# A change to a kernel

A Trainium2 kernel in raw Bass for eight cores. Each change is traced through the code before it is run; then its result is given, and at the end why.

## The inputs

From the reference program:

~~~python
D_MODEL = 1024
BATCH = 8
SEQ = 2048
DEPTH = 1
DEC_BATCH = 128
DEC_SEQ = 8
EPS = 1e-5
W_MIX = D_MODEL
W_CONV = W_MIX // 2
W_SSM = W_MIX - W_CONV
CONV_W = 3
SSM_H = 16
N_GROUPS = W_SSM // SSM_H
STATE_P = 64
D_FF = ((8 * D_MODEL // 3 + 255) // 256) * 256
def setup_inputs(seed: int = 0) -> dict:
    key = jax.random.key(seed)
    ks = jax.random.split(key, 26)
    nrm = jax.random.normal
    lam_im_base = math.pi * jnp.arange(STATE_P, dtype=jnp.float32)
    return {
        'x_prompt': nrm(ks[0], (BATCH, SEQ, D_MODEL), jnp.float32),
        'x_sample': nrm(ks[1], (DEC_BATCH, DEC_SEQ, D_MODEL), jnp.float32),
        'cache_conv': nrm(ks[2], (DEPTH, DEC_BATCH, CONV_W - 1, W_CONV), jnp.float32),
        'state_ssm_re': 0.5 * nrm(ks[3], (DEPTH, DEC_BATCH, N_GROUPS, STATE_P), jnp.float32),
        'state_ssm_im': 0.5 * nrm(ks[4], (DEPTH, DEC_BATCH, N_GROUPS, STATE_P), jnp.float32),
        'norm_mix': 1.0 + 0.02 * nrm(ks[5], (DEPTH, D_MODEL), jnp.float32),
        'w_in': nrm(ks[6], (DEPTH, D_MODEL, 3 * W_CONV + W_SSM), jnp.float32) * D_MODEL ** -0.5,
        'conv_w': nrm(ks[7], (DEPTH, CONV_W, W_CONV), jnp.float32) * CONV_W ** -0.5,
        'ssm_lam_re': -0.5 + 0.01 * nrm(ks[8], (DEPTH, N_GROUPS, STATE_P), jnp.float32),
        'ssm_lam_im': lam_im_base + 0.01 * nrm(ks[9], (DEPTH, N_GROUPS, STATE_P), jnp.float32),
        'ssm_log_dt': jax.random.uniform(ks[10], (DEPTH, N_GROUPS), jnp.float32,
                                         minval=math.log(1e-3), maxval=math.log(1e-1)),
        'ssm_b_re': nrm(ks[11], (DEPTH, N_GROUPS, STATE_P, SSM_H), jnp.float32) * (2 * SSM_H) ** -0.5,
        'ssm_b_im': nrm(ks[12], (DEPTH, N_GROUPS, STATE_P, SSM_H), jnp.float32) * (2 * SSM_H) ** -0.5,
        'ssm_c_re': nrm(ks[13], (DEPTH, N_GROUPS, SSM_H, STATE_P), jnp.float32) * STATE_P ** -0.5,
        'ssm_c_im': nrm(ks[14], (DEPTH, N_GROUPS, SSM_H, STATE_P), jnp.float32) * STATE_P ** -0.5,
        'ssm_d': nrm(ks[15], (DEPTH, W_SSM), jnp.float32),
        'w_glu': nrm(ks[16], (DEPTH, W_SSM, W_SSM), jnp.float32) * W_SSM ** -0.5,
        'b_glu': 0.01 * nrm(ks[17], (DEPTH, W_SSM), jnp.float32),
        'w_out': nrm(ks[18], (DEPTH, W_MIX, D_MODEL), jnp.float32) * W_MIX ** -0.5,
        'norm_ffn': 1.0 + 0.02 * nrm(ks[19], (DEPTH, D_MODEL), jnp.float32),
        'w_gate': nrm(ks[20], (DEPTH, D_MODEL, D_FF), jnp.float32) * D_MODEL ** -0.5,
        'w_up': nrm(ks[21], (DEPTH, D_MODEL, D_FF), jnp.float32) * D_MODEL ** -0.5,
        'w_down': nrm(ks[22], (DEPTH, D_FF, D_MODEL), jnp.float32) * D_FF ** -0.5,
        'norm_final': 1.0 + 0.02 * nrm(ks[23], (D_MODEL,), jnp.float32),
    }
~~~

## The kernel

This version passes the check below. Parts that the changes do not touch are left out, as marked.

~~~python
import math
from contextlib import ExitStack
from itertools import cycle
import numpy as np
import concourse.bass as bass
import concourse.mybir as mybir
from concourse.bass_utils import run_bass_kernel_spmd
F32 = mybir.dt.float32
BF16 = mybir.dt.bfloat16
AF = mybir.ActivationFunctionType
ALU = mybir.AluOpType
MUL, ADD, SUB = ALU.mult, ALU.add, ALU.subtract
# ... lines 13 to 18 left out
NTILE = 17
NC_ = 272
NCP = 256
INV2PI = 1.0 / (2.0 * math.pi)
# ... lines 23 to 32 stand in the diff
W_ORDER = [12, 13, 14, 15, 8, 4, 9, 5, 0, 10, 6, 1, 11, 7, 2, 3]
NWI = 6
SLOT = {m: n % NWI for n, m in enumerate(W_ORDER)}
class Sig:
    def __init__(self, sem, at, known):
        self.sem = sem
# ... lines 39 to 41 left out
    def up(self, key, by=1):
        self.n += by
        self.at[key] = self.n
        return by
    def __call__(self, key):
        return self.sem, self.at[key] if self.known else 1
class Banks:
# ... lines 49 to 51 left out
    def turn(self, b, key, sig, by):
        was = self.holder[b]
        self.holder[b] = (sig, by)
        self.of[key] = b
        return [] if was is None else [was[0](was[1])]
# ... lines 57 to 60 left out
def program(counts, known):
    nc = bass.Bass("TRN2", target_bir_lowering=False)
    dt_in = lambda n, s: nc.dram_tensor(n, s, F32, kind="ExternalInput").ap()
# ... lines 64 to 66 left out
    parb_d = dt_in("parb", [128, NPB])
# ... lines 68 to 82 left out
    with ExitStack() as st, nc.allow_non_contiguous_dma(reason="small param layouts"):
# ... lines 84 to 86 left out
        T = lambda name, off, shape, dt=F32: nc.alloc_sbuf_tensor_at(name, list(shape), dt, offset=base + off)
        PSUM = st.enter_context(nc.psum_tensor("PSUM", [128, 8, 512], F32))
        def sig(name):
            return Sig(st.enter_context(nc.semaphore("s_" + name)), counts.setdefault(name, {}), known)
# ... lines 91 to 97 left out
        XR = [T("XR%d" % i, o, [128, D]) for i, o in enumerate((103424, 107520, 111616, 115712, 174848, 178944))]
        X2 = [T("X2_%d" % i, o, [128, D]) for i, o in enumerate(
            (142080, 146176, 87040, 91136, 95232, 99328, 103424, 107520))]
        XN = [T("XN%d" % i, o, [128, D], BF16) for i, o in enumerate((119808, 121856, 158944, 192384))]
        ZR = [T("Z%d" % i, 125184 + i * 4352, [128, 2, 4, NC_], BF16) for i in range(2)]
        IDF = T("IDF", 123904, [128, 2, 128])
        G1B = T("G1B", 125184, [128, D])
        BDR = T("BDR", 125184 + 4096, [128, 16, 32])
        NBDI = T("NBDI", 125184 + 4096 + 2048, [128, 16, 32])
        COS = [T("COS%d" % i, 133888 + i * 8192, [128, 4, NCP]) for i in range(2)]
        SIN = [T("SIN%d" % i, 133888 + i * 8192 + 4096, [128, 4, NCP]) for i in range(2)]
        S1 = T("S1", 150272, [128, 2, 2, NCP])
        S2 = T("S2", 150272 + 4096, [128, 2, 2, NCP])
        S3 = T("S3", 150272 + 8192, [128, 2, 2, NCP])
        PARP = T("PARP", 152320, [128, NPB - NPT])
        WIN = [T("WIN%d" % i, 162560 + i * 2048, [128, 8, 128], BF16) for i in range(NWI)]
# ... lines 114 to 118 left out
        GT = [T("GT%d" % i, 125184 + i * 1024, [128, 436], BF16) for i in range(4)]
        G2B = T("G2B", 69632, [128, D])
        JNK0 = T("JNK0", 67584, [128, D], BF16)
        PB = [T("PB%d" % i, o, [128, 8, 16, 16]) for i, o in enumerate((133888, 142080, 87040, 95232))]
# ... lines 123 to 130 stand in the diff
            t = T(name, q_off[0], [128, n])
            q_off[0] += n * 4
            return t
# ... lines 134 to 140 left out
        bbr, qb, bbi, qd = (qt(n) for n in ("bbr", "qb", "bbi", "qd"))
        PART = mt("PART", [128, NPT])
        PARA = mt("PARA", [128, NPA])
# ... lines 144 to 151 left out
        L9R = mt("L9R", [128, 16, 9])
        L9I = mt("L9I", [128, 16, 9])
# ... lines 154 to 163 left out
        G3B = T("G3B", 191488, [128, D])
        X1R = [T("X1R%d" % i, i * 4096, [128, D]) for i in range(4)]
        YO = [T("YO%d" % i, 16384 + i * 4096, [128, D]) for i in range(3)]
# ... lines 167 to 174 stand in the diff
        STX = [sig("stx%d" % i) for i in range(8)]
        LDX1 = [sig("ldx1_%d" % i) for i in range(4)]
        STY = [sig("sty%d" % i) for i in range(3)]
        STO = sig("sto")
        TR, PJ, BTP, KTM, EP, ES, YP, GL, WO, GU, DN = (
            sig(n) for n in ("tr", "pj", "btp", "ktm", "ep", "es", "yp", "gl", "wo", "gu", "dn"))
        PA, SQ, RT, XTA, UBA, MKA, KTA, TBA, XCA, HAL, CAA, GEL, ZHA, SGA, SLA = (
            sig(n) for n in ("pa", "sq", "rt", "xta", "uba", "mka", "kta", "tba", "xca", "hal", "caa", "gel",
                             "zha", "sga", "sla"))
        PV, RCP, XNV, XTV, VXV, LV, TPV, MXV, ZNV, GTV, X1V, ACV, Y1V, YOV, KTV, TBV = (
            sig(n) for n in ("pv", "rcp", "xnv", "xtv", "vxv", "lv", "tpv", "mxv", "znv", "gtv", "x1v",
                             "acv", "y1v", "yov", "ktv", "tbv"))
        PP, CHP = (sig(n) for n in ("pp", "chp"))
        BK = Banks()
        pt_ = lambda o, n: PART[:, o:o + n]
        pp_ = lambda o, n: PARP[:, o - NPT:o - NPT + n]
        HPI = PARA[:, A_HPI:A_HPI + 1]
        IOTA = PARA[:, A_IOTA:A_IOTA + NCP]
        M_ = [PARA[:, A_M:A_M + 1], PARA[:, A_M + 1:A_M + 2]]
# ... lines 194 to 200 stand in the diff
        pbo = lambda n: PB[n][:, :, :, :].rearrange("p q a h -> p (q a) h")
        b8 = lambda t: w16(t).unsqueeze(1).to_broadcast([128, 8, 16, 16])
        b16 = lambda t: t[:, :].unsqueeze(2).to_broadcast([128, 16, 16])
        h16 = lambda o: pp_(o, 256).rearrange("p (a h) -> p a h", h=16)
        w16 = lambda t: t[:, :].rearrange("p (a h) -> p a h", h=16)
        c4 = lambda o: h16(o).unsqueeze(2).to_broadcast([128, 16, 9, 16])
        l4 = lambda t: t[:, :, :].unsqueeze(3).to_broadcast([128, 16, 9, 16])
# ... lines 208 to 215 left out
        def tensor(e):
            eight = cycle(range(8))
            four = cycle(range(4))
            def tr(ci, t):
                i = t % 4
                e.wait_ge(*XNV((ci, t)))
                if ci == 0 and t == 0:
                    e.wait_ge(*PP("idb"))
                for hh in range(2):
                    b = next(eight)
                    for w in BK.turn(b, ("tr", ci, t, hh), xt_sig(ci, t, hh), (ci, t, hh)):
# ... lines 227 to 238 left out
            def proj(ring, m, q, by, key):
# ... lines 240 to 244 left out
                for w in BK.turn(b, ("pj", m, q), by, key):
# ... lines 246 to 257 left out
            def e_prompt(j):
                e.wait_ge(*MKA((j, 3)))
                e.wait_ge(*ub_sig(j)((j, 4)))
                for k in range(4):
                    for w in BK.turn(4 + k, ("e", j, k), LV, ("s2", j, k // 2)):
# ... lines 263 to 287 left out
            def b_table(j):
                e.wait_ge(*PV("tb1"))
                e.wait_ge(*PP(("idh", 1)))
# ... lines 291 to 301 left out
            def k_table():
# ... lines 303 to 305 left out
                e.wait_ge(*PP("nbd1"))
                e.wait_ge(*PV("cli"))
# ... lines 308 to 314 left out
                mm.then_inc(KTM.sem, KTM.up("kt"))
            def y_out(j, ring):
# ... lines 317 to 322 left out
                for s in range(8):
                    b = next(ring)
                    for w in BK.turn(b, ("y", j, s), GEL, (j, s)):
# ... lines 326 to 336 left out
            def glu(q):
                lo, hi = CH5[q]
                e.wait_ge(*GEL((3, (hi - 1) // NC_)))
                for m in range(4):
                    b = next(eight)
                    for w in BK.turn(b, ("gl", q, m), SGA, (q, m)):
# ... lines 343 to 347 left out
            def w_out(t):
                e.wait_ge(*GTV((last_q(t), 3)))
                for half in range(2):
                    b = next(eight)
                    for w in BK.turn(b, ("wo", t, half), X1V, (t, half)):
# ... lines 353 to 357 left out
            def gate_up(f, q):
# ... lines 359 to 363 left out
                for gi, by in ((0, SLA), (1, ACV)):
                    b = next(eight)
                    for w in BK.turn(b, ("gu", f, q, gi), by, (f, q)):
# ... lines 367 to 371 left out
            def down(t):
# ... lines 373 to 376 left out
                for half in range(2):
                    b = next(eight)
                    for w in BK.turn(b, ("dn", t, half), Y1V, (t, half)):
# ... lines 380 to 386 left out
            for q in range(5):
                for t in range(need_t(q), need_t(min(q + 1, 4))):
                    tr(0, t)
# ... lines 390 to 396 stand in the diff
            for q in range(5):
                cx(0, q)
            k_table()
# ... lines 400 to 431 left out
        def scalar(e):
# ... lines 433 to 439 left out
            def sq0(t):
                e.wait_ge(*LDX[t % 6](("x", t)))
                if t:
                    e.wait_ge(*SQ((0, t - 1)))
                sq(0, t, XR[t % 6][:, :], JNK0[:, :])
            def xt(ci, t, hh):
                b = BK.of["tr", ci, t, hh]
                e.wait_ge(*TR((ci, t, hh)))
                e.copy(out=XT[:, hh * 4:hh * 4 + 4, t * 128:(t + 1) * 128],
                       in_=PSUM[:, b, :].rearrange("p (k c) -> p k c", k=4)).then_inc(XTA.sem, XTA.up((ci, t, hh)))
            def xts(ci, t):
                for hh in range(2):
                    if xt_sig(ci, t, hh) is XTA:
                        xt(ci, t, hh)
# ... lines 454 to 461 left out
            def mask(j, g):
                b = BK.of["bt", j, g]
                e.wait_ge(*BTP((j, g)))
                if (j, g) == (0, 0):
                    e.wait_ge(*PV("tb1"))
# ... lines 467 to 473 stand in the diff
                    pr = 4 * j + k
                    e.activation(out=SIN[j % 2][:, k, :], in_=IOTA, func=AF.Copy, scale=F8[:, pr:pr + 1]).then_inc(
                        TBA.sem, TBA.up(("a", j, k)))
# ... lines 477 to 491 left out
            def halo(j):
# ... lines 493 to 495 left out
                e.mul(out=v[:, 0:2, 0:1], in_=PARA[:, 0:2].unsqueeze(2), mul=0.0).then_inc(HAL.sem, HAL.up(("z", j)))
                e.copy(out=v[:, 0:2, NCP:NC_], in_=CCH[:, j, :, :]).then_inc(HAL.sem, HAL.up(("c", j)))
                e.copy(out=OSC[:, j, :, :], in_=v[:, 8:10, NCP - 1:NC_]).then_inc(HAL.sem, HAL.up(("o", j)))
            def tap(j):
                if j == 0:
                    e.wait_ge(*PV("cli"))
# ... lines 502 to 509 left out
            def z_const(i):
                e.mul(out=ZR[i][:, :, :, 0:1], in_=PARA[:, 0:8].rearrange("p (a b c) -> p a b c", a=2, b=4),
                      mul=0.0).then_inc(ZHA.sem, ZHA.up(("c", i)))
            def z_h0(j):
                if j >= 2:
                    e.wait_ge(*YP((j - 2, 7)))
                e.copy(out=ZR[j % 2][:, :, :, NCP:NC_], in_=H0[:, :, 4 * j:4 * j + 4, :]).then_inc(
                    ZHA.sem, ZHA.up(("h", j)))
# ... lines 518 to 525 left out
            e.dma_start(out=PART[:, :], in_=parb_d[:, 0:NPT]).then_inc(LDPT.sem, LDPT.up(0, 16))
            e.dma_start(out=PARA[:, :], in_=para_d).then_inc(LDPA.sem, LDPA.up(0, 16))
            e.wait_ge(*PP("idf"))
            e.activation(out=ZPO[:, 0, 0:1], in_=idf[:, 0:1], func=AF.Exp).then_inc(PA.sem, PA.up("warm"))
            e.wait_ge(*LDPT(0))
# ... lines 531 to 536 stand in the diff
            e.activation(out=t3(p9[1]), in_=t3(p9[0]), func=AF.Abs).then_inc(PA.sem, PA.up("p91a"))
            e.wait_ge(*PA("p91a"))
# ... lines 539 to 545 stand in the diff
            sq0(3)
            rt(0, 2, 2)
            xts(0, 0)
            xts(0, 1)
            sq0(4)
            sq0(5)
# ... lines 552 to 554 left out
            for t in range(6, 9):
                sq0(t)
# ... lines 557 to 559 left out
            for t in range(9, 12):
                sq0(t)
# ... lines 562 to 565 left out
            for t in range(12, 15):
                sq0(t)
            rt(0, 12, 3)
            for t in range(9, 11):
                xts(0, t)
            ubs(1)
# ... lines 572 to 592 stand in the diff
            e.wait_ge(*KTV("kt"))
            e.wait_ge(*PP("kt0"))
            for k in range(4):
                pq = slice(32 * k, 32 * k + 32)
                for e_ in range(2):
# ... lines 598 to 609 stand in the diff
                    halo(i)
                if 0 < i < 3:
                    angles(i + 1)
                if i == 3:
# ... lines 614 to 618 left out
                if i < 3:
                    xc(i + 1, 0)
                    xc(i + 1, 1)
                    if i:
                        z_h0(i + 1)
# ... lines 624 to 663 left out
        def vector(e):
            def tt(o, a, b, op, key, *after):
                for k in after:
                    e.wait_ge(*PV(k))
                e.tensor_tensor(out=o, in0=a, in1=b, op=op).then_inc(PV.sem, PV.up(key))
            def rnd(o, a, key, *after):
                for k in after:
                    e.wait_ge(*PV(k))
                e.tensor_scalar(out=o, in0=a, scalar1=MAGIC, scalar2=MAGIC, op0=ADD, op1=SUB).then_inc(
                    PV.sem, PV.up(key))
            def less1(o, a, key, *after):
                for k in after:
                    e.wait_ge(*PV(k))
                e.tensor_scalar(out=o, in0=a, scalar1=-1.0, scalar2=None, op0=ADD).then_inc(PV.sem, PV.up(key))
            def quot0(p, lr, li, s0, s1):
                tt(s0, lr, lr, MUL, p + "s0")
                tt(s1, li, li, MUL, p + "s1")
                tt(s0, s0, s1, ADD, p + "s", p + "s1")
                e.wait_ge(*PV(p + "s"))
                e.reciprocal(out=s0, in_=s0).then_inc(PV.sem, PV.up(p + "r"))
            def quot1(p, nr, Li, lr, li, o_r, o_i, s0, s1, *after):
# ... lines 685 to 687 left out
                tt(o_r, o_r, s1, ADD, p + "c", p + "b")
                tt(s1, nr, li, MUL, p + "f", p + "c")
                tt(o_r, o_r, s0, MUL, p + "qr", p + "c")
                tt(o_i, o_i, s1, SUB, p + "g", p + "f")
                tt(o_i, o_i, s0, MUL, p + "qi", p + "g")
# ... lines 693 to 695 left out
            def xn0(t, n=2):
                rcp(0, t, n)
                e.wait_ge(*RCP((0, t)))
                for u in range(t, t + n):
                    if u == 0:
                        e.wait_ge(*LDG1(0))
                    if u >= 4:
                        e.wait_ge(*TR((0, u - 4, 1)))
                    e.scalar_tensor_tensor(out=XN[u % 4][:, :], in0=XR[u % 6][:, :], scalar=RS[0][:, u:u + 1],
                                           in1=G1B[:, :], op0=MUL, op1=MUL).then_inc(XNV.sem, XNV.up((0, u)))
            def xn1(t):
                rcp(1, t, 1)
                e.wait_ge(*RCP((1, t)))
                e.scalar_tensor_tensor(out=XN[t % 4][:, :], in0=X2[t % 8][:, :], scalar=RS[1][:, t:t + 1],
                                       in1=G2B[:, :], op0=MUL, op1=MUL).then_inc(XNV.sem, XNV.up((1, t)))
            def xt(ci, t):
                if xt_sig(ci, t, 1) is XTA:
                    return
                b = BK.of["tr", ci, t, 1]
                e.wait_ge(*TR((ci, t, 1)))
                e.tensor_copy(out=XT[:, 4:8, t * 128:(t + 1) * 128],
                              in_=PSUM[:, b, :].rearrange("p (k c) -> p k c", k=4)).then_inc(
                    XTV.sem, XTV.up((ci, t, 1)))
            def turn(j):
                e.wait_ge(*TBA(("a", j, 3)))
                e.tensor_scalar(out=t3(COS[j % 2]), in0=t3(SIN[j % 2]), scalar1=MAGIC, scalar2=MAGIC, op0=ADD,
                                op1=SUB).then_inc(TBV.sem, TBV.up(("r", j)))
            def unturn(j):
                e.wait_ge(*TBV(("r", j)))
                e.tensor_tensor(out=t3(SIN[j % 2]), in0=t3(SIN[j % 2]), in1=t3(COS[j % 2]), op=SUB).then_inc(
                    TBV.sem, TBV.up(("t", j)))
            def vx(j, q):
                lo, hi = CH5[q]
                b = BK.of["pj", 4 + j, q]
                e.wait_ge(*PJ((4 + j, q)))
                e.wait_ge(*XCA((j, q)))
                if j == 1 and q == 0:
                    e.wait_ge(*TR((0, 16, 1)))
                if j >= 2 and q == 0:
                    e.wait_ge(*HAL(("o", j - 2)))
                e.tensor_tensor(out=flat(VX[j % 2])[:, 2 * NC_ + lo:2 * NC_ + hi], in0=PSUM[:, b, 0:hi - lo],
                                in1=XC[(5 * j + q) % 2][:, 0:hi - lo], op=MUL).then_inc(VXV.sem, VXV.up((j, q)))
            def mix(j, q):
                lo, hi = CH5[q]
                b = BK.of["pj", j, q]
                e.wait_ge(*PJ((j, q)))
                e.tensor_tensor(out=MIX[j][:, lo:hi], in0=PSUM[:, b, 0:hi - lo], in1=caf[j][:, lo:hi],
                                op=MUL).then_inc(MXV.sem, MXV.up((j, q)))
            def taps(j, k):
                vf = flat(VX[j % 2])
                if k == 1:
                    e.wait_ge(*HAL(("c", j)))
                    e.wait_ge(*CAA(j))
                else:
                    e.wait_ge(*TPV((j, 1)))
                e.scalar_tensor_tensor(out=caf[j], in0=vf[:, k * NC_:k * NC_ + 8 * NC_],
                                       scalar=PARA[:, A_CW + 3 * j + k:A_CW + 3 * j + k + 1], in1=caf[j], op0=MUL,
                                       op1=ADD).then_inc(TPV.sem, TPV.up((j, k)))
            def scan_part(j, hk, part):
                c, s, z = COS[j % 2], SIN[j % 2], ZR[j % 2]
                ks = slice(2 * hk, 2 * hk + 2)
                cb = c[:, ks, :].unsqueeze(1).to_broadcast([128, 2, 2, NCP])
                sn = s[:, ks, :].unsqueeze(1).to_broadcast([128, 2, 2, NCP])
                ev = PSUM[:, 4 + 2 * hk:6 + 2 * hk, :].rearrange("p k (r c) -> p r k c", r=2)
                if part == 0:
                    if hk == 0:
                        e.wait_ge(*EP(j))
                        e.wait_ge(*TBA(("sin", j)))
                    e.tensor_tensor(out=f4(S1), in0=ev, in1=cb, op=MUL).then_inc(LV.sem, LV.up(("s1", j, hk)))
                    if j or hk:
                        e.wait_ge(*LV(("p1", j, 0) if hk else ("p1", j - 1, 1)))
                    e.tensor_tensor(out=f4(S2), in0=ev, in1=sn, op=MUL).then_inc(LV.sem, LV.up(("s2", j, hk)))
                if part == 1:
                    e.wait_ge(*LV(("s2", j, hk)))
                    e.tensor_tensor(out=S3[:, 0], in0=S1[:, 0], in1=S2[:, 1], op=ADD).then_inc(
                        LV.sem, LV.up(("a", j, hk)))
                    e.tensor_tensor(out=S3[:, 1], in0=S1[:, 1], in1=S2[:, 0], op=SUB).then_inc(
                        LV.sem, LV.up(("b", j, hk)))
                if part == 2:
                    e.wait_ge(*LV(("b", j, hk)))
                    for ri in range(2):
                        for kk in range(2):
                            pr = 4 * j + 2 * hk + kk
                            e.tensor_tensor_scan(out=S1[:, ri, kk, :], data0=RR[:, pr:pr + 1].to_broadcast([128, NCP]),
                                                 data1=S3[:, ri, kk, :], initial=0.0, op0=MUL, op1=ADD).then_inc(
                                LV.sem, LV.up(("sc" if ri + kk == 2 else (ri, kk), j, hk)))
                if part == 3:
                    e.wait_ge(*LV(("sc", j, hk)))
                    e.tensor_tensor(out=f4(S2), in0=f4(S1), in1=cb, op=MUL).then_inc(LV.sem, LV.up(("cm", j, hk)))
                    e.tensor_tensor(out=f4(S3), in0=f4(S1), in1=sn, op=MUL).then_inc(LV.sem, LV.up(("sm", j, hk)))
                if part == 4:
                    e.wait_ge(*LV(("sm", j, hk)))
                    if hk == 0:
# ... lines 789 to 792 left out
                    two = (((S2, 0), (S3, 1), SUB), ((S3, 0), (S2, 1), ADD))
                    for ri, (a, b, op) in enumerate(two):
                        e.tensor_tensor(out=z[:, ri, ks, 1:NCP], in0=a[0][:, a[1], :, 0:NCP - 1],
                                        in1=b[0][:, b[1], :, 0:NCP - 1], op=op).then_inc(
                            LV.sem, LV.up(("z%d" % ri, j, hk)))
# ... lines 798 to 803 stand in the diff
            e.wait_ge(*PA("dtp"))
            tt(f2(aap), lrp, f2(dtp), MUL, "aap")
            e.scalar_tensor_tensor(out=f2(tup), in0=lip, scalar=INV2PI, in1=f2(dtp), op0=MUL, op1=MUL).then_inc(
                PV.sem, PV.up("tup"))
            e.wait_ge(*LDPA(0))
            tt(t3(p9[0]), u9(tup), i9, MUL, "p90", "tup")
            rnd(t3(p9[1]), t3(p9[0]), "p91r", "p90")
            tt(t3(L9R), u9(aap), i9, MUL, "L9e")
            tt(t3(p9[0]), t3(p9[0]), t3(p9[1]), SUB, "p90s", "p91r")
            e.tensor_scalar(out=f2(inv), in0=f2(tup), scalar1=8.0, scalar2=None, op0=MUL).then_inc(PV.sem, PV.up("inv"))
            rnd(f2(F8), f2(inv), "F8r", "inv")
            tt(f2(F8), f2(inv), f2(F8), SUB, "F8", "F8r")
            e.wait_ge(*PA("p90s"))
            tt(t3(L9I), t3(L9R), t3(p9[0]), MUL, "L9I")
            tt(t3(L9R), t3(L9R), t3(p9[1]), MUL, "L9R", "L9I")
            less1(f2(tup), L9R[:, :, 1], "Pn", "L9R")
            quot1("P", f2(tup), L9I[:, :, 1], lrp, lip, f2(qr), f2(qi), f2(ta), f2(tb), "Pn")
            xn0(0)
            e.wait_ge(*LDPP(0))
            tt(w16(bbr), h16(O_BR), b16(qr), MUL, "d0", "Pqi")
            tt(w16(qb), h16(O_BI), b16(qi), MUL, "d1")
            tt(w16(bbi), h16(O_BI), b16(qr), MUL, "d2")
            tt(w16(qd), h16(O_BR), b16(qi), MUL, "d3")
            tt(f2(bbr), f2(bbr), f2(qb), SUB, "bbr", "d3")
            tt(f2(bbi), f2(bbi), f2(qd), ADD, "bbi")
            xn0(2)
# ... lines 830 to 892 stand in the diff
                    vx(i + 1, 0)
                else:
                    mix(3, 0)
                    mix(3, 1)
                scan_part(i, 1, 2)
                if i < 3:
                    vx(i + 1, 1)
                else:
                    mix(3, 2)
                    mix(3, 3)
                scan_part(i, 1, 3)
                if i < 3:
                    taps(i, 1)
                    vx(i + 1, 2)
                else:
                    mix(3, 4)
                scan_part(i, 1, 4)
                if i < 3:
                    taps(i, 0)
                    vx(i + 1, 3)
            es = PSUM[:, 4:8, 0:128].rearrange("p k (r j b) -> p r j k b", r=2, j=4)
            z4 = lambda ri: ZN[:, ri, :, :].rearrange("p (j k) b -> p j k b", j=4)
            l8 = lambda t: t[:, :, 8].unsqueeze(2).to_broadcast([128, 16, 16])
# ... lines 916 to 919 left out
            for ri, (c0, c1, op) in enumerate(((L9R, L9I, SUB), (L9I, L9R, ADD))):
# ... lines 921 to 927 left out
                for j in range(4):
                    e.tensor_tensor(out=z4(ri)[:, j], in0=z4(ri)[:, j], in1=es[:, ri, j], op=ADD).then_inc(
# ... lines 930 to 937 left out
            e.wait_ge(*LDG2(0))
            for t in range(NTILE):
                x = X2[t % 8]
                e.wait_ge(*LDX2[t % 8](t))
                for half in range(2):
# ... lines 943 to 945 left out
                    e.tensor_tensor(out=xs, in0=PSUM[:, b, :], in1=xs, op=ADD).then_inc(X1V.sem, X1V.up((t, half)))
                if t:
                    xn1(t - 1)
                if t >= 3:
                    xt(1, t - 3)
            xn1(16)
            xt(1, 14)
            xt(1, 15)
            xt(1, 16)
# ... lines 955 to 965 left out
            e.wait_ge(*LDG3(0))
            for t in range(NTILE):
                x = X1R[t % 4]
                e.wait_ge(*LDX1[t % 4](t))
                for half in range(2):
# ... lines 971 to 973 left out
                    e.tensor_tensor(out=xs, in0=PSUM[:, b, :], in1=xs, op=ADD).then_inc(Y1V.sem, Y1V.up((t, half)))
# ... lines 975 to 980 left out
        def gpsimd(e):
            def load_win(n):
                i, m = n % NWI, W_ORDER[n]
                if n >= NWI:
                    e.wait_ge(*PJ((W_ORDER[n - NWI], 4)))
                e.dma_start(out=WIN[i][:, :, :].rearrange("p k c -> p (k c)"), in_=win_d[m]).then_inc(
                    LDW[i].sem, LDW[i].up(m, 16))
# ... lines 988 to 996 left out
            e.memset(idf, 1.0).then_inc(PP.sem, PP.up("idf"))
            e.wait_ge(*PP("idf"))
            e.affine_select(out=idg, in_=idf, pattern=[[-1, 128]], compare_op=ALU.is_equal, fill=0.0, base=0,
                            channel_multiplier=1).then_inc(PP.sem, PP.up("idg"))
            e.wait_ge(*PP("idg"))
            e.tensor_copy(out=IDB[:, :], in_=idg).then_inc(PP.sem, PP.up("idb"))
            for e_ in range(2):
                e.memset(IDH[e_][:, :], 0.0).then_inc(PP.sem, PP.up(("iz", e_)))
            for r in range(2):
                e.memset(TB[r][:, :].bitcast(F32), 0.0).then_inc(PP.sem, PP.up("tz"))
            e.memset(BDR[:, :, :], 0.0).then_inc(PP.sem, PP.up("bd"))
            e.memset(NBDI[:, :, :], 0.0).then_inc(PP.sem, PP.up("nbd"))
            e.wait_ge(*PP("nbd"))
            for e_ in range(2):
                ps = slice(e_ * 64, e_ * 64 + 64)
# ... lines 1012 to 1042 stand in the diff
                ps = slice(e_ * 64, e_ * 64 + 64)
                cs = slice(e_ * 16, e_ * 16 + 16)
                e.tensor_copy(out=CH[ps, :, :, 0, cs], in_=CLR[ps, :, 1:9, :]).then_inc(CHP.sem, CHP.up((0, e_)))
                e.wait_ge(*CHP((0, e_)))
                e.tensor_scalar(out=CH[ps, :, :, 1, cs], in0=CLI[ps, :, 1:9, :], scalar1=-1.0, scalar2=1.0, op0=MUL,
                                op1=MUL).then_inc(CHP.sem, CHP.up("last" if e_ else (1, e_)))
                e.wait_ge(*CHP("last" if e_ else (1, e_)))
            for i in range(4):
                for n in ((10, 11), (12, 13, 14), (15,), ())[i]:
                    load_win(n)
# ... lines 1053 to 1078 left out
            e.wait_ge(*XNV((1, 16)))
# ... lines 1080 to 1086 left out
        def sync(e):
            def load_x(t):
                if t >= 6:
                    e.wait_ge(*XNV((0, t - 6)))
                e.dma_start(out=XR[t % 6][:, :], in_=x_d[t * 128:(t + 1) * 128, :]).then_inc(
                    LDX[t % 6].sem, LDX[t % 6].up(("x", t), 16))
# ... lines 1093 to 1096 left out
                e.dma_start(out=X1R[t % 4][:, :], in_=x1_s[t * 128:(t + 1) * 128, :]).then_inc(
                    LDX1[t % 4].sem, LDX1[t % 4].up(t, 16))
            load_x(0)
            load_x(1)
# ... lines 1101 to 1109 stand in the diff
                LDCC.sem, LDCC.up(0, 16))
            e.wait_ge(*LV(("sm", 3, 1)))
            load_x2(0)
# ... lines 1113 to 1122 left out
            e.dma_start(out=G2B[:, :], in_=g2_d.partition_broadcast(128)).then_inc(LDG2.sem, LDG2.up(0, 16))
            for t in range(2, 8):
                load_x2(t)
            for t in range(NTILE):
# ... lines 1127 to 1129 left out
                if t >= 2 and t + 6 < NTILE:
                    e.wait_ge(*STX[(t - 2) % 8](t - 2))
                    e.wait_ge(*XNV((1, t - 2)))
                    load_x2(t + 6)
            e.wait_ge(*TR((1, 15, 1)))
            e.dma_start(out=G3B[:, :], in_=g3_d.partition_broadcast(128)).then_inc(LDG3.sem, LDG3.up(0, 16))
# ... lines 1136 to 1159 left out
def kernel(x_prompt, x_sample, cache_conv, state_ssm_re, state_ssm_im,
           norm_mix, w_in, conv_w, ssm_lam_re, ssm_lam_im, ssm_log_dt,
           ssm_b_re, ssm_b_im, ssm_c_re, ssm_c_im, ssm_d, w_glu, b_glu, w_out,
           norm_ffn, w_gate, w_up, w_down, norm_final):
    f = lambda a: np.ascontiguousarray(np.asarray(a, dtype=np.float32))
# ... lines 1165 to 1167 left out
    def pl(a):
        a = f(a).reshape((16, 2, 64) + np.shape(a)[3:])
        a = np.moveaxis(a, 0, 2)
        return a.reshape(128, -1)
    ldt = f(ssm_log_dt).reshape(32)
    ld_p = np.broadcast_to(ldt.reshape(16, 2).T[:, None, :], (2, 64, 16)).reshape(128, 16)
    c_p = lambda a: np.transpose(f(a).reshape(1, 32, 16, 64), (0, 1, 3, 2))
    drep = np.zeros((128, 4, 16), np.float32)
    dsk = f(ssm_d).reshape(4, 128)
# ... lines 1177 to 1184 stand in the diff
    e_of = (np.arange(128) // 16) % 2
    par_c[:, A_M] = (e_of == 0)
    par_c[:, A_M + 1] = (e_of == 1)
    par_c[:, A_EPS] = EPS
    par_c[:, A_HPI] = math.pi / 2
    par_c[:, A_IOTA:A_IOTA + NCP] = np.arange(NCP, dtype=np.float32)[None]
    wg = f(w_gate).reshape(8, 128, NF, 128)
    wu = f(w_up).reshape(8, 128, NF, 128)
    wgu = np.transpose(np.stack([wg, wu], axis=0), (3, 2, 0, 1, 4))
    shared = {
        "para": f(par_c), "parb": f(parb),
        "g1": f(norm_mix).reshape(D), "g2": f(norm_ffn).reshape(D), "g3": f(norm_final).reshape(D),
        "win": f(np.transpose(f(w_in).reshape(8, 128, 16, 128), (2, 1, 0, 3))).reshape(16, 128, 1024),
        "wglu": f(w_glu).reshape(4, 128, 512), "wout": f(w_out).reshape(8, 128, D),
        "wgu": f(wgu).reshape(NF, 128, 2048), "wd": f(w_down).reshape(NF, 128, D),
# ... lines 1200 to 1206 left out
    for c in range(NCORES):
        m = dict(shared)
        xx = np.concatenate([np.transpose(xp[c].reshape(NCP, 8, D), (1, 0, 2)),
                             np.transpose(xs[c * 16:(c + 1) * 16], (1, 0, 2))], axis=1)
        m["x"] = f(xx).reshape(NPOS, D)
        h = np.stack([hr[0, c * 16:(c + 1) * 16], hi[0, c * 16:(c + 1) * 16]], axis=0)
        m["h0"] = f(np.transpose(h.reshape(2, 16, 16, 2, 64), (3, 4, 0, 2, 1))).reshape(128, 512)
        m["cch"] = f(np.transpose(cc[0, c * 16:(c + 1) * 16].reshape(16, 2, 4, 128), (3, 2, 1, 0))).reshape(128, 128)
# ... lines 1215 to 1217 left out
    ys = [r["y"].reshape(8, NC_, D) for r in rs]
    y_prompt = np.stack([np.transpose(y[:, :NCP], (1, 0, 2)).reshape(2048, D) for y in ys])
    y_sample = np.concatenate([np.transpose(y[:, NCP:], (1, 0, 2)) for y in ys], axis=0)
    cv = [np.transpose(r["convo"].reshape(128, 4, 2, 17), (3, 2, 1, 0)).reshape(17, 2, 512) for r in rs]
    conv_p = np.stack([v[0] for v in cv]).reshape(1, 8, 2, 512)
    conv_s = np.concatenate([v[1:] for v in cv], axis=0).reshape(1, 128, 2, 512)
    zp = [np.transpose(r["zpo"].reshape(2, 64, 2, 16), (2, 3, 0, 1)).reshape(2, 32, 64) for r in rs]
    re_p = np.stack([z[0] for z in zp]).reshape(1, 8, 32, 64)
    im_p = np.stack([z[1] for z in zp]).reshape(1, 8, 32, 64)
    zn = [np.transpose(r["zno"].reshape(2, 64, 2, 16, 16), (2, 4, 3, 0, 1)).reshape(2, 16, 32, 64) for r in rs]
    re_s = np.concatenate([z[0] for z in zn], axis=0).reshape(1, 128, 32, 64)
    im_s = np.concatenate([z[1] for z in zn], axis=0).reshape(1, 128, 32, 64)
    return (y_prompt.astype(np.float32), y_sample.astype(np.float32), conv_p.astype(np.float32),
            re_p.astype(np.float32), im_p.astype(np.float32), conv_s.astype(np.float32),
            re_s.astype(np.float32), im_s.astype(np.float32))
~~~

## The check

Each version is built for the chip and then run in the instruction-level simulator with its race detector on. The run must end, and the outputs must be finite and agree with the reference within bounds. A version can fail by a data race, a semaphore race, a deadlock, NaN or inf, wrong values, a read of memory that it has not written, or a refusal by the build. The simulator fills memory that was never written with NaN and refuses most reads of bytes that still belong to an earlier tile.

## Change 1, to the kernel above

~~~diff
--- before.py
+++ after.py
@@ -23,10 +23,10 @@
 TWO_PI = 6.2831845
 MAGIC = 12582912.0
 O_LR, O_LI, O_LD = 0, 16, 32
-NPT = 48
-O_BR, O_BI, O_CR, O_CI = 48, 304, 560, 816
-O_DREP = 1072
-NPB = 1136
+O_I9, O_DREP = 48, 64
+NPT = 128
+O_BR, O_BI, O_CR, O_CI = 128, 384, 640, 896
+NPB = 1152
 A_BG, A_CW, A_M, A_EPS, A_HPI, A_IOTA = 0, 4, 16, 18, 19, 20
 NPA = 276
 CH5 = [(lo, min(lo + 436, NPOS)) for lo in range(0, NPOS, 436)]
@@ -123,8 +123,7 @@
         TB = [T("TB%d" % i, o, [128, 4112], BF16) for i, o in enumerate((53248, 183040))]
         CLR = T("CLR", 34816, [128, 16, 9, 16])
         CLI = T("CLI", 34816 + 9216, [128, 16, 9, 16])
-        CLP = T("CLP", 133888, [128, 16, 9, 16])
-        CLQ = T("CLQ", 143104, [128, 16, 9, 16])
+        CLP = T("CLP", 143104, [128, 16, 9, 16])
         q_off = [61472]
         m_off = [199424]
         def qt(name, n=256):
@@ -167,8 +166,8 @@
         JNK = T("JNK", 28672, [128, D], BF16)
         LDX = [sig("ldx%d" % i) for i in range(6)]
         LDX2 = [sig("ldx2_%d" % i) for i in range(8)]
-        LDPT, LDPA, LDG1, LDPP, LDH0, LDCC, LDG2, LDG3 = (
-            sig(n) for n in ("ldpt", "ldpa", "ldg1", "ldpp", "ldh0", "ldcc", "ldg2", "ldg3"))
+        LDPT, LDPA, LDG1, LDPP, LDPC, LDH0, LDCC, LDG2, LDG3 = (
+            sig(n) for n in ("ldpt", "ldpa", "ldg1", "ldpp", "ldpc", "ldh0", "ldcc", "ldg2", "ldg3"))
         LDW = [sig("ldw%d" % i) for i in range(NWI)]
         LDGLU, LDWO, LDWD = sig("ldglu"), sig("ldwo"), sig("ldwd")
         LDGU = [sig("ldgu%d" % i) for i in range(3)]
@@ -194,7 +193,7 @@
         f2 = lambda t: t[:, :]
         t3 = lambda t: t[:, :, :]
         f4 = lambda t: t[:, :, :, :]
-        i9 = IOTA[:, 0:9].unsqueeze(1).to_broadcast([128, 16, 9])
+        i9 = pt_(O_I9, 9).unsqueeze(1).to_broadcast([128, 16, 9])
         u9 = lambda t: t[:, :].unsqueeze(2).to_broadcast([128, 16, 9])
         l8q = lambda t: t[:, :, 0:8].rearrange("p a q -> p q a").unsqueeze(3).to_broadcast([128, 8, 16, 16])
         tbo = lambda r: TB[r][:, 16:].rearrange("p (m c) -> p m c", c=32)[:, :, 0:16]
@@ -390,7 +389,7 @@
                 xt_ready(0, q)
                 for j in range(4):
                     proj(eight, 12 + j, q, ub_sig(j), (j, q))
-                if q == 1:
+                if q == 3:
                     for j in range(4):
                         b_table(j)
             e_prompt(0)
@@ -467,7 +466,8 @@
                 e.copy(out=BLT[:, j, 2 * g:2 * g + 2, :, :].rearrange("p q r s -> p (q r s)"),
                        in_=PSUM[:, b, :]).then_inc(MKA.sem, MKA.up((j, g)))
             def angles(j):
-                e.wait_ge(*PV("clr" if j == 0 else "cli"))
+                if j < 2:
+                    e.wait_ge(*PV("cli" if j else "tb0"))
                 if j >= 2:
                     e.wait_ge(*LV(("sm", j - 2, 1)))
                 for k in range(4):
@@ -531,6 +531,7 @@
             e.activation(out=f2(dtp), in_=pt_(O_LD, 16), func=AF.Exp).then_inc(PA.sem, PA.up("dtp"))
             e.wait_ge(*PV("aap"))
             e.activation(out=f2(RR), in_=f2(aap), func=AF.Exp, scale=8.0).then_inc(PA.sem, PA.up("RR"))
+            sq0(0)
             e.wait_ge(*PV("L9e"))
             e.activation(out=t3(L9R), in_=t3(L9R), func=AF.Exp).then_inc(PA.sem, PA.up("L9R"))
             e.wait_ge(*PV("p90s"))
@@ -539,7 +540,6 @@
             e.activation(out=t3(p9[1]), in_=t3(p9[1]), func=AF.Sin, scale=-TWO_PI, bias=HPI).then_inc(
                 PA.sem, PA.up("p91c"))
             e.activation(out=t3(p9[0]), in_=t3(p9[0]), func=AF.Sin, scale=TWO_PI).then_inc(PA.sem, PA.up("p90s"))
-            sq0(0)
             sq0(1)
             rt(0, 0, 2)
             sq0(2)
@@ -572,21 +572,27 @@
             sq0(15)
             sq0(16)
             rt(0, 15, 2)
-            for j in range(4):
-                for g in range(4):
-                    mask(j, g)
             for t in range(11, 14):
                 xts(0, t)
+            angles(0)
             ubs(2)
             for t in range(14, 17):
                 xts(0, t)
             ubs(3)
-            angles(0)
+            for j in range(4):
+                for g in range(4):
+                    mask(j, g)
             ubs(4)
             sines(0)
-            angles(1)
+            e.wait_ge(*XNV((0, 16)))
+            e.wait_ge(*LDH0(0))
+            z_const(0)
+            z_h0(0)
+            z_const(1)
+            z_h0(1)
             for q in range(5):
                 xc(0, q)
+            angles(1)
             e.wait_ge(*LDCC(0))
             halo(0)
             b = BK.of["kt"]
@@ -598,12 +604,6 @@
                     cs = slice(32 * k + 16 * e_, 32 * k + 16 * e_ + 16)
                     e.activation(out=KT[pq, :, :, cs], in_=kv(b)[pq], func=AF.Copy, scale=M_[e_][pq]).then_inc(
                         KTA.sem, KTA.up("last" if (k, e_) == (3, 1) else (k, e_)))
-            e.wait_ge(*XNV((0, 16)))
-            e.wait_ge(*LDH0(0))
-            z_const(0)
-            z_h0(0)
-            z_const(1)
-            z_h0(1)
             for i in range(4):
                 if i:
                     xc(i, 4)
@@ -798,6 +798,25 @@
                         e.tensor_tensor(out=ZPO[:, ri, 4 * j + 2 * hk:4 * j + 2 * hk + 2],
                                         in0=a[0][:, a[1], :, NCP - 1], in1=b[0][:, b[1], :, NCP - 1],
                                         op=op).then_inc(LV.sem, LV.up(("p%d" % ri, j, hk)))
+            def first_half(i):
+                scan_part(i, 0, 0)
+                vx(i, 4)
+                mix(i - 1, 0)
+                mix(i - 1, 1)
+                scan_part(i, 0, 1)
+                mix(i - 1, 2)
+                scan_part(i, 0, 2)
+                mix(i - 1, 3)
+                mix(i - 1, 4)
+                scan_part(i, 0, 3)
+                if i < 3:
+                    turn(i + 1)
+                if i == 3:
+                    taps(3, 1)
+                    taps(3, 0)
+                scan_part(i, 0, 4)
+                if i < 3:
+                    unturn(i + 1)
             lrp, lip = pt_(O_LR, 16), pt_(O_LI, 16)
             e.wait_ge(*LDPT(0))
             quot0("P", lrp, lip, f2(ta), f2(tb))
@@ -830,63 +849,52 @@
             tt(f4(PB[0]), l8q(L9R), b8(bbr), MUL, "pb0", "bbi")
             xt(0, 1)
             xn0(4)
-            tt(f4(PB[3]), l8q(L9I), b8(bbr), MUL, "pb3")
+            tt(f4(PB[1]), l8q(L9I), b8(bbi), MUL, "pb1")
             xt(0, 3)
             xn0(6, 3)
-            e.wait_ge(*PP("pb1"))
             e.wait_ge(*PP("tz"))
-            tt(tbo(0), pbo(0), pbo(1), SUB, "tb0", "pb0")
+            tt(tbo(0), pbo(0), pbo(1), SUB, "tb0", "pb1")
             xt(0, 5)
+            tt(f4(PB[3]), l8q(L9I), b8(bbr), MUL, "pb3")
             xn0(9, 3)
-            e.wait_ge(*PP("pb2"))
-            tt(tbo(1), pbo(2), pbo(3), ADD, "tb1", "pb3")
             xt(0, 7)
-            tt(f4(CLR), c4(O_CR), l4(L9R), MUL, "clr0")
+            tt(f4(PB[2]), l8q(L9R), b8(bbi), MUL, "pb2")
             xn0(12, 3)
+            tt(tbo(1), pbo(2), pbo(3), ADD, "tb1", "pb2")
             xt(0, 9)
             xt(0, 11)
             xn0(15, 2)
             xt(0, 13)
+            xt(0, 15)
+            e.wait_ge(*LDPC(0))
+            tt(f4(CLR), c4(O_CR), l4(L9R), MUL, "clr0")
+            tt(f4(CLP), c4(O_CI), l4(L9I), MUL, "clp")
             tt(f4(CLI), c4(O_CR), l4(L9I), MUL, "cli0")
-            xt(0, 15)
-            e.wait_ge(*PP("clp"))
-            tt(f4(CLR), f4(CLR), f4(CLP), SUB, "clr", "clr0")
+            tt(f4(CLR), f4(CLR), f4(CLP), SUB, "clr", "clp")
             turn(0)
+            tt(f4(CLP), c4(O_CI), l4(L9R), MUL, "clq", "clr")
             unturn(0)
-            e.wait_ge(*PP("clq"))
-            tt(f4(CLI), f4(CLI), f4(CLQ), ADD, "cli", "cli0")
+            tt(f4(CLI), f4(CLI), f4(CLP), ADD, "cli", "clq")
+            vx(0, 0)
+            scan_part(0, 0, 0)
+            vx(0, 1)
+            scan_part(0, 0, 1)
+            scan_part(0, 0, 2)
+            vx(0, 2)
+            scan_part(0, 0, 3)
+            vx(0, 3)
             turn(1)
+            scan_part(0, 0, 4)
             unturn(1)
-            for q in range(5):
-                vx(0, q)
+            vx(0, 4)
             b = BK.of["kt"]
             e.wait_ge(*KTM("kt"))
             e.tensor_tensor(out=kv(b)[:, :, 0, :], in0=kv(b)[:, :, 0, :],
-                            in1=pp_(O_DREP, 64).rearrange("p (j h) -> p j h", j=4), op=ADD).then_inc(
+                            in1=pt_(O_DREP, 64).rearrange("p (j h) -> p j h", j=4), op=ADD).then_inc(
                 KTV.sem, KTV.up("kt"))
-            e.wait_ge(*KTV("kt"))
             for i in range(4):
-                scan_part(i, 0, 0)
                 if i:
-                    vx(i, 4)
-                    mix(i - 1, 0)
-                    mix(i - 1, 1)
-                scan_part(i, 0, 1)
-                if i:
-                    mix(i - 1, 2)
-                scan_part(i, 0, 2)
-                if i:
-                    mix(i - 1, 3)
-                    mix(i - 1, 4)
-                scan_part(i, 0, 3)
-                if 0 < i < 3:
-                    turn(i + 1)
-                if i == 3:
-                    taps(3, 1)
-                    taps(3, 0)
-                scan_part(i, 0, 4)
-                if 0 < i < 3:
-                    unturn(i + 1)
+                    first_half(i)
                 scan_part(i, 1, 0)
                 scan_part(i, 1, 1)
                 if i < 3:
@@ -1012,31 +1020,29 @@
                 e.tensor_copy(out=IDH[e_][ps, :], in_=idg[ps, :]).then_inc(PP.sem, PP.up(("idh", e_)))
                 e.wait_ge(*PP(("idh", e_)))
             e.wait_ge(*LDX[1](("x", 1)))
-            for n in range(NWI):
+            for n in range(4):
                 load_win(n)
-            e.wait_ge(*PV("bbi"))
-            e.tensor_tensor(out=f4(PB[1]), in0=l8q(L9I), in1=b8(bbi), op=MUL).then_inc(PP.sem, PP.up("pb1"))
-            e.tensor_tensor(out=f4(PB[2]), in0=l8q(L9R), in1=b8(bbi), op=MUL).then_inc(PP.sem, PP.up("pb2"))
+            e.wait_ge(*LDX[4](("x", 16)))
+            load_win(4)
+            load_win(5)
+            e.wait_ge(*XNV((0, 16)))
             for e_ in range(2):
                 ps = slice(e_ * 64, e_ * 64 + 64)
                 cs = slice(e_ * 16, e_ * 16 + 16)
-                e.wait_ge(*PP("nbd%d" % (e_ - 1) if e_ else "pb2"))
+                if e_:
+                    e.wait_ge(*PP("nbd0"))
                 e.tensor_copy(out=BDR[ps, :, cs], in_=w16(bbr)[ps]).then_inc(PP.sem, PP.up("bd%d" % e_))
                 e.wait_ge(*PP("bd%d" % e_))
                 e.tensor_scalar(out=NBDI[ps, :, cs], in0=w16(bbi)[ps], scalar1=-1.0, scalar2=1.0, op0=MUL,
                                 op1=MUL).then_inc(PP.sem, PP.up("nbd%d" % e_))
             e.wait_ge(*PP("nbd1"))
-            e.wait_ge(*PV("tb0"))
-            e.tensor_tensor(out=f4(CLP), in0=c4(O_CI), in1=l4(L9I), op=MUL).then_inc(PP.sem, PP.up("clp"))
-            e.tensor_tensor(out=f4(CLQ), in0=c4(O_CI), in1=l4(L9R), op=MUL).then_inc(PP.sem, PP.up("clq"))
-            for n in range(6, 10):
-                load_win(n)
-            e.wait_ge(*XNV((0, 16)))
             e.memset(KT[:, :, :, :], 0.0).then_inc(PP.sem, PP.up("kt0"))
             e.wait_ge(*TR((0, 15, 1)))
             e.wait_ge(*BTP((3, 3)))
             e.memset(CH[:, :, :, :, :].rearrange("p a b c d -> p (a b c d)").bitcast(F32), 0.0).then_inc(
                 PP.sem, PP.up("ch0"))
+            for n in range(6, 10):
+                load_win(n)
             e.wait_ge(*PP("ch0"))
             e.wait_ge(*PV("cli"))
             for e_ in range(2):
@@ -1101,9 +1107,10 @@
             e.dma_start(out=G1B[:, :], in_=g1_d.partition_broadcast(128)).then_inc(LDG1.sem, LDG1.up(0, 16))
             load_x(2)
             load_x(3)
-            e.dma_start(out=PARP[:, :], in_=parb_d[:, NPT:NPB]).then_inc(LDPP.sem, LDPP.up(0, 16))
+            e.dma_start(out=PARP[:, 0:512], in_=parb_d[:, NPT:O_CR]).then_inc(LDPP.sem, LDPP.up(0, 16))
             for t in range(4, NTILE):
                 load_x(t)
+            e.dma_start(out=PARP[:, 512:1024], in_=parb_d[:, O_CR:NPB]).then_inc(LDPC.sem, LDPC.up(0, 16))
             e.dma_start(out=H0[:, :, :, :].rearrange("p a b c -> p (a b c)"), in_=h0_d).then_inc(
                 LDH0.sem, LDH0.up(0, 16))
             e.dma_start(out=CCH[:, :, :, :].rearrange("p a b c -> p (a b c)"), in_=cch_d).then_inc(
@@ -1177,8 +1184,9 @@
     for h in range(16):
         drep[h::16, :, h] = dsk[:, h::16].T
     parb = np.concatenate([
-        pl(ssm_lam_re), pl(ssm_lam_im), ld_p, pl(ssm_b_re), pl(ssm_b_im), pl(c_p(ssm_c_re)), pl(c_p(ssm_c_im)),
-        drep.reshape(128, 64)], axis=1)
+        pl(ssm_lam_re), pl(ssm_lam_im), ld_p, np.tile(np.arange(16, dtype=np.float32), (128, 1)),
+        drep.reshape(128, 64), pl(ssm_b_re), pl(ssm_b_im), pl(c_p(ssm_c_re)), pl(c_p(ssm_c_im)),
+        ], axis=1)
     par_c = np.zeros((128, NPA), np.float32)
     par_c[:, A_BG:A_BG + 4] = f(b_glu).reshape(4, 128).T
     par_c[:, A_CW:A_CW + 12] = np.transpose(f(conv_w).reshape(3, 4, 128), (2, 1, 0)).reshape(128, 12)
~~~

### Trace

1. The hunks, in order.
 - Constants: `NPT` goes 48 to 128, with I9 and DREP inside PART. B and C start at 128, `NPB` is 1152, and PARP is 1024 words.
 - `CLP` moves to 143104 and `CLQ` goes.
 - New signal `LDPC`.
 - `i9` reads PART at 48.
 - Tensor: `b_table` runs after q == 3.
 - Scalar `angles`: the waits become tb0 for j = 0 and cli for j = 1.
 - Scalar: `sq0(0)` is earlier, masks are later, and `z_const`/`z_h0` for 0 and 1 move ahead of `xc(0, q)` and the kt wait.
 - Vector: the products pb1, pb2, clp and clq arrive from gpsimd. Half of scan 0 runs before kt, and the `KTV` wait goes.
 - Gpsimd: those products go. BDR/NBDI are filled after `XNV((0, 16))`, and weight loads are split and moved.
 - Sync: PARP arrives in two loads.
 - Host: `parb` is reordered.

2. Does the host layout match the constants? The columns are lam_re 0–15, lam_im 16–31, ld 32–47, arange 48–63, drep 64–127, then four blocks of 256 at 128, 384, 640 and 896, ending at 1152. `pp_` subtracts 128, so O_CR maps to 512, where the second load starts. `i9` takes 9 of 16 values. PART is read after `LDPT` by scalar and vector, and `LDPC` is waited on before `clr0`. These agree.

3. Do the vector products have their inputs? tb0 waits for pb1, which follows pb0 on the same in-order counter, and for `PP("tz")`. tb1 waits for pb2, which follows pb3. pb1 and pb2 read bbi with no own wait, but pb0 has waited for bbi. All operands are SBUF fp32, legal for VectorE.

4. Does the new CLP place clash? CLP is 16·9·16·4 = 9216 bytes, 143104–152320. PB1 is 142080–150272, read last by tb0, which completes before tb1's wait on pb2 passes. SIN1 (146176–150272) is written by `angles(1)` after cli, the last reader of CLP. S1 starts at 150272, so its first 2048 bytes are CLP's tail. `scan_part(0, 0, 0)` writes S1 two vector instructions after cli reads CLP, and its printed waits (EP, TBA sin) name nothing after cli. The old order had `turn(1)` and the KTV wait in between. The read precedes the write in one in-order queue; the Trainium skill describes a drain between vector instructions but warns that it is no fence for read-after-write. Whether this write-after-read counts is left open; it is not needed below.

5. Does angles(0) write too early? SIN0 is 137984–142080, inside PB0 (133888–142080). The last reader of PB0 is tb0, and `angles(0)` waits for tb0. CLP no longer lies there. That write is ordered.

6. Can the moved masks block the machine? Tensor runs q = 0..3, then `b_table`, then q = 4. Scalar runs ubs(2), xts 14–16, ubs(3), masks, ubs(4), which is the same order. Mask (0,0) waits for tb1, and vector reaches tb1 without needing a mask. `load_win(4)` waits for x 16, whose load needs XNV of tile 10, which needs no weight from slot 4. No cycle appears in the printed lines.

7. What waits left the z block when it moved? It used to stand after `e.wait_ge(*KTV("kt"))`. Vector raises that after `KTM("kt")`, so tensor's `k_table` was finished. Now only `XNV((0, 16))` and `LDH0(0)` stand directly in front. Which bytes are written?
 - ZR is `[128, 2, 4, 272]` BF16, 4352 bytes, with rows of 544 bytes.
 - ZR0 is 125184–129536 and ZR1 is 129536–133888.
 - G1B is 125184–129280, BDR 129280–131328, NBDI 131328–133376.
 - The XNV wait covers G1B, whose last reader is `xn0`. It does not cover BDR or NBDI.

8. By hand, `z_const(1)` writes column 0 of eight rows: 129536, 130080, 130624, 131168 (BDR) and 131712, 132256, 132800 (NBDI), then 133344 (NBDI). `z_h0(1)` writes columns 256–271: 130048–130080 for row 0 and so on to row 7 at 133856–133888, past NBDI's end. `z_h0(0)` row 7 writes 129504–129536, also inside BDR.

9. Who else uses those bytes? Gpsimd runs `e.tensor_copy(out=BDR[ps, :, cs], in_=w16(bbr)[ps])` and the NBDI `tensor_scalar`. This version puts them after gpsimd's own `e.wait_ge(*XNV((0, 16)))`. So scalar's z writes and gpsimd's fills are released by the same event. `k_table` waits for `PP("nbd1")` and cli, so it uses the tables after that; its matmul operand lines are left out.

10. Could some other edge order scalar after gpsimd? The scalar items before z are ubs(0..4), masks, angles(0) and sines(0).
 - Projections 12–15 use weights n = 0..3, loaded before the fills.
 - `b_table` waits for tb1 and idh, both raised before the fills.
 - `angles(0)` waits for tb0, from vector.
 - The printed bodies of `z_const` and `z_h0` (j < 2) wait for nothing.
 - `nbd1` is awaited only by gpsimd and by `k_table`, and `k_table` comes after `cx(0, q)` on tensor, later than anything z depends on.

 The reverse order is absent too: gpsimd waits for no `ZHA` before filling. The two writers are unordered, on different engines, over the same SBUF bytes.

11. Does a later line hide it? If z lands after the fill, `k_table` finds bf16 zeros and H0 values inside its fp32 tables and kt is wrong. If the fill lands after z, ZR's column 0 and H0 columns hold table bytes for y_out. The same storage must serve both, and kt is taken after the z writes are already permitted, so either order corrupts something. Tensor's reads also have no printed edge ahead of the z writes, unlike before.

12. The remaining places: DREP moved to PART, so kt's own PARP read no longer overlaps S2. `BTP((3, 3))` before the CH memset is kept. `load_win(6..9)` wait on PJ of q = 4, which needs none of those weights.

13. Ranking: the unordered writes of ZR0/ZR1 against BDR/NBDI exist on every schedule, and wrong kt or y values would follow from them. The S1-over-CLP tail is secondary. The race detector should be expected to stop on the scalar z writes against gpsimd's fills or tensor's reads of the tables.

Verdict before the run: it fails with a data race (chance of passing: 4 in 100).

### Result

The version failed with a data race.

~~~text
RaceCondition: Single-core race (core 0)
WRITE(Z0_85) without proper synchronization with prior op WRITE(BDR_89) which is Pool instruction #24, but this WRITE is only synchronized with Pool instructions through #15.
Prior Instruction I-7967 :  PL TensorCopy out=[dt.float32@BDR_89_set+32784:[[512, 64], [32, 16], [1, 16]]] in=[dt.float32@bbr_126_set+16384:[[256, 64], [1, 256]]]  update:S[s_pp]++1
Current Instruction I-5963 : ACT TensorCopy out=[dt.bfloat16@Z0_85_set+256:[[2176, 128], [272, 8], [1, 16]]] in=[dt.float32@H0_132_set:[[512, 128], [256, 2], [1, 64]]]  update:S[s_zha]++1
~~~

## Trying a fix

Steps 7 to 10 found this: `z_h0(0)`, writing Z0_85 with 16 columns per row, meets gpsimd's second BDR_89 fill, Pool #24, with Pool ordered only through #15. Step 4's S1-over-CLP tail, and S2 over PARP, need the `cli` wait too.

~~~diff
--- before.py
+++ after.py
@@ -585,4 +585,8 @@
             ubs(4)
             sines(0)
+            for q in range(5):
+                xc(0, q)
+            angles(1)
+            e.wait_ge(*KTM("kt"))
             e.wait_ge(*XNV((0, 16)))
             e.wait_ge(*LDH0(0))
@@ -591,7 +595,4 @@
             z_const(1)
             z_h0(1)
-            for q in range(5):
-                xc(0, q)
-            angles(1)
             e.wait_ge(*LDCC(0))
             halo(0)
@@ -876,4 +877,5 @@
             unturn(0)
             tt(f4(CLI), f4(CLI), f4(CLP), ADD, "cli", "clq")
+            e.wait_ge(*PV("cli"))
             vx(0, 0)
             scan_part(0, 0, 0)
@@ -885,7 +887,7 @@
             vx(0, 3)
             turn(1)
+            vx(0, 4)
             scan_part(0, 0, 4)
             unturn(1)
-            vx(0, 4)
             b = BK.of["kt"]
             e.wait_ge(*KTM("kt"))
~~~

`KTM("kt")` follows tensor's wait for `nbd1` and its table reads, so both fills and reads precede the z writes. `vx(0, 4)` goes ahead of part 4, which likely waits for `ZHA`, so no bank that `k_table` takes should need vector beyond that point. The `cli` wait orders S1 and S2 after CLP and PARP. The main risk is a wait cycle through left-out bank lines, or a race of `xc(0, q)`, whose address is left out, now ahead of scalar's `cli` wait. Chance of passing: 70 in 100.

The patched version passed the check.

The run confirms that the named race is gone and no wait cycle appeared; the patched version was not run on a chip. `KTM("kt")` cures it, but gives up z's place ahead of `k_table` and of `xc(0, q)`. The try's "S2 over PARP, need the `cli` wait too" is false: `clq` reads PARP last, and `cli` waits for `clq`. Only the overlap with CLP could turn on that wait, and no run showed that it needs one. Moving `vx(0, 4)` guessed at left-out lines; neither it nor the `cli` wait was tested alone.

## Why change 1 failed

Two engines' accesses to shared bytes, at least one of them a write, need a semaphore path; the code and the message show it. Before the change, `e.wait_ge(*KTV("kt"))` gave it: vector raises that after `KTM("kt")`, and `k_table` waits for `PP("nbd1")`. A chip is exposed too: the Trainium skill says engines run in parallel and synchronize only through semaphores, so table or state bytes can be overwritten (not run).

The trace in hindsight. Steps 7 to 10 decided it: the lost `KTV` wait, the addresses, and the fills released by the same XNV.

Step 3 is false: "All operands are SBUF fp32"; `tbo(0)` and `tbo(1)` are views of TB, which is BF16.

Fill, `k_table`, then z corrupts nothing, and that is the order which the patched version enforces and passes with. Step 10's absence of other edges rested partly on left-out lines, and its list of scalar items before z leaves out `sq0`, `rt` and `xts`; the message settles it.

Step 4's S1 over CLP stays open: the patched version still overlaps them but adds `e.wait_ge(*PV("cli"))`, and no run tried the z repair without it. Step 4 did not list that S1 and S2 also cover PARP; the wait for `clq` in front of `cli` already orders this.

To carry over. When a block that writes reused SBUF is moved ahead of a wait, list every earlier tenant of those bytes that the wait ordered, and check each against the waits left, especially if that tenant's writer moves later in the same change.
